# A change to a kernel

A Trainium2 kernel in Tile. Each change is traced through the code before it is run; then its result is given, and at the end why.

## The inputs

From the reference program:

~~~python
D_MODEL = 1024
BATCH = 1
SEQ = 256
DEPTH = 2
HEAD_DIM = 64
ROPE_DIM = HEAD_DIM // 4
ROPE_THETA = 500000.0
RMS_EPS = 1e-6
Q_BLOCK = 128
NEG_INF = -1e30
POS_BIG = 1e30
MOBA_HEADS = 6
MOBA_BLOCK = 256
MOBA_TOPK = 3
NSA_HEADS = 4
NSA_CMP_LEN = 32
NSA_CMP_STRIDE = 16
NSA_CMP_HIDDEN = 4 * HEAD_DIM
NSA_SLC_BLOCK = 64
NSA_SLC_TOPN = 16
NSA_WINDOW = 512
FOX_HEADS = 6
N_BRANCH = 3
MOBA_W = MOBA_HEADS * HEAD_DIM
NSA_W = NSA_HEADS * HEAD_DIM
FOX_W = FOX_HEADS * HEAD_DIM
IN_SPLITS = (MOBA_W,) * 4 + (NSA_W,) + (HEAD_DIM,) * 6 + (3 * NSA_HEADS, NSA_W) + (FOX_W,) * 3 + (FOX_HEADS, FOX_W, N_BRANCH * D_MODEL)
IN_COLS = sum(IN_SPLITS)
ATTN_SCALE = HEAD_DIM ** -0.5
kernel_name = "hybrid_moba_nsa_fox_gated"
_drawn_inputs = setup_inputs
def setup_inputs(seed: int = 0) -> dict:
    key = jax.random.key(seed)
    ks = jax.random.split(key, 16)
    f32 = jnp.float32
    def nrm(k, shape, scale):
        return jax.random.normal(k, shape, f32) * scale
    cmp_in = NSA_CMP_LEN * HEAD_DIM
    return {
        'x': nrm(ks[0], (BATCH, SEQ, D_MODEL), 1.0),
        'norm_g': 1.0 + nrm(ks[1], (DEPTH, D_MODEL), 0.02),
        'w_in': nrm(ks[2], (DEPTH, D_MODEL, IN_COLS), D_MODEL ** -0.5),
        'b_f': 3.0 + nrm(ks[3], (DEPTH, FOX_HEADS), 0.5),
        'b_gate': nrm(ks[4], (DEPTH, N_BRANCH * D_MODEL), 0.01),
        'moba_qk_g': 1.0 + nrm(ks[5], (DEPTH, 2, HEAD_DIM), 0.02),
        'nsa_q_g': 1.0 + nrm(ks[6], (DEPTH, HEAD_DIM), 0.02),
        'nsa_k_g': 1.0 + nrm(ks[7], (DEPTH, 3, HEAD_DIM), 0.02),
        'fox_qk_g': 1.0 + nrm(ks[8], (DEPTH, 2, HEAD_DIM), 0.02),
        'cmp_pe': nrm(ks[9], (DEPTH, 2, NSA_CMP_LEN, HEAD_DIM), 0.1),
        'cmp_w1': nrm(ks[10], (DEPTH, 2, cmp_in, NSA_CMP_HIDDEN), cmp_in ** -0.5),
        'cmp_w2': nrm(ks[11], (DEPTH, 2, NSA_CMP_HIDDEN, HEAD_DIM), NSA_CMP_HIDDEN ** -0.5),
        'w_up_moba': nrm(ks[12], (DEPTH, MOBA_W, D_MODEL), MOBA_W ** -0.5),
        'w_up_nsa': nrm(ks[13], (DEPTH, NSA_W, D_MODEL), NSA_W ** -0.5),
        'w_up_fox': nrm(ks[14], (DEPTH, FOX_W, D_MODEL), FOX_W ** -0.5),
        'w_out': nrm(ks[15], (DEPTH, D_MODEL, D_MODEL), D_MODEL ** -0.5),
    }
def setup_inputs(seed=0):
    import zlib
    import numpy as np
    out = dict(_drawn_inputs(seed))
    spreads = {}
    factors = {'norm_g': 6.865,
     'b_gate': 8.0,
     'moba_qk_g': 8.0,
     'nsa_q_g': 8.0,
     'nsa_k_g': 8.0,
     'fox_qk_g': 8.0,
     'cmp_pe': 4.179}
    for name, (base, spread) in spreads.items():
        noise = np.random.default_rng([zlib.crc32(name.encode()), seed]).standard_normal(out[name].shape)
        drawn = base * np.exp(spread * noise) if base else spread * noise
        out[name] = __import__('jax').numpy.asarray(drawn.astype(out[name].dtype))
    for name, factor in factors.items():
        out[name] = (out[name] * factor).astype(out[name].dtype)
    return out
~~~

## The kernel

This version passes the check below. Parts that the changes do not touch are left out, as marked.

~~~python
from contextlib import ExitStack
import numpy as np
import concourse.bass as bass
import concourse.tile as tile
from concourse import mybir
from concourse._compat import with_exitstack
F32 = mybir.dt.float32
F32R = mybir.dt.float32r
AF = mybir.ActivationFunctionType
ALU = mybir.AluOpType
AX = mybir.AxisListType
PSUM = bass.MemoryType.PSUM
S, D, L, HD = 256, 1024, 2, 64
KD = D // 128
NT = S // 128
EPS = 1e-6
THETA = 500000.0
SCALE = HD ** -0.5
MH, NH, FH = 6, 4, 6
CL, CS, CH = 32, 16, 256
NCMP = (S - CL) // CS + 1
NEG = -1e30
BIG = 3e38
C_MQ, C_MK, C_MV, C_MZ = 0, 384, 768, 1152
C_NQ, C_KW = 1536, 2048
C_FQ, C_FK, C_FV, C_FF = 2444, 2828, 3212, 3596
C_GL = 3986
K_TRI, K_MASK, K_CMASK, K_CM01 = 0, 128, 384, 448
K_COS, K_SIN, K_CROPE, K_SEL, K_E = 512, 544, 576, 608, 640
K_GCOL, K_PET, K_W2, K_END = 648, 664, 728, 1240
R_G, R_BF, R_NC, R_END = 0, 256, 268, 396
def shape_tables():
    t = np.arange(S)
    inv = (np.float32(THETA) ** (-np.arange(0, 16, 2, dtype=np.float32) / np.float32(16))).astype(np.float32)
    def rope(pos):
        ang = (pos.astype(np.float32)[:, None] * inv[None, :]).astype(np.float32).astype(np.float64)
        c, s = np.cos(ang), np.sin(ang)
        return (np.concatenate([c, c], 1).astype(np.float32),
                np.concatenate([-s, s], 1).astype(np.float32))
# ... lines 40 to 55 left out
    for kv in range(2):
        for part in range(2):
            for j in range(NCMP):
                k[(kv * 2 + part) * 16 + j, K_SEL + kv * NCMP + j] = 1.0
    for h in range(FH):
        k[h::32, K_E + h] = 1.0
    return k
def lay_out(inputs):
    big = ("x", "w_in", "b_gate", "cmp_w1", "w_up_moba", "w_up_nsa", "w_up_fox", "w_out")
    a = {n: np.ascontiguousarray(inputs[n]) for n in big}
    a["first"] = np.concatenate([np.eye(128, dtype=np.float32), inputs["norm_g"].reshape(L * KD, 128).T], 1)
    gains = np.concatenate([inputs[n].reshape(-1, HD) for n in ("moba_qk_g", "nsa_q_g", "nsa_k_g", "fox_qk_g")], 0)
    a["small"] = np.concatenate([
# ... lines 69 to 76 left out
def trunk(ctx, tc, x, w_in, b_gate, cmp_w1, w_up_moba, w_up_nsa, w_up_fox, w_out, first_d, small_d, row_d, out):
    nc = tc.nc
    V, A, G, T = nc.vector, nc.scalar, nc.gpsimd, nc.tensor
    HEADS, STAG, SECOND, LAG_S, LAG_P, LAG_B, PV = 2, 2.0, 2.0, 3.5, 2.0, 3.0, 0.1
    ctx.enter_context(tc.manual_schedule(engines={mybir.EngineType.PE}))
    const = ctx.enter_context(tc.tile_pool(name="const", bufs=1))
    lay = ctx.enter_context(tc.tile_pool(name="lay", bufs=1))
    pgs = ctx.enter_context(tc.tile_pool(name="pgs", bufs=18))
    wst = ctx.enter_context(tc.tile_pool(name="wst", bufs=3))
    wsp = ctx.enter_context(tc.tile_pool(name="wsp", bufs=6))
    wk = ctx.enter_context(tc.tile_pool(name="wk", bufs=2))
    sm = ctx.enter_context(tc.tile_pool(name="sm", bufs=2))
    pacc = ctx.enter_context(tc.tile_pool(name="pacc", bufs=4, space=PSUM))
    pat = ctx.enter_context(tc.tile_pool(name="pat", bufs=3, space=PSUM))
    po = ctx.enter_context(tc.tile_pool(name="po", bufs=1, space=PSUM))
    first = const.tile([128, 144], F32, name="first")
    nc.sync.dma_start(first, first_d)
    ident, ngc = first[:, 0:128], first[:, 128:144]
    xs = [const.tile([128, D], F32, name=f"x{t}") for t in range(NT)]
    def load_x(t):
        for h in range(2):
            c = slice(h * 512, h * 512 + 512)
            nc.sync.dma_start(xs[t][:, c], x[0, t * 128:(t + 1) * 128, c])
    load_x(0)
    tabs = const.tile([128, K_END], F32, name="tabs")
    row = const.tile([128, R_END], F32, name="row")
    ones1 = const.tile([128, 128], F32, name="ones1")
    zer = const.tile([128, 1], F32, name="zer")
    gcol = tabs[:, K_GCOL:K_GCOL + 16]
    peT = tabs[:, K_PET:K_PET + L * CL].rearrange("p (l i) -> p l i", l=L)
    w2s = tabs[:, K_W2:K_END].rearrange("p (l v c d) -> p l v c d", l=L, v=2, c=2)
# ... lines 108 to 110 left out
    selr = const.tile([128, FH], F32R, name="selr")
    cpos = const.tile([128, S], F32R, name="cpos")
    cneg = const.tile([128, S], F32R, name="cneg")
    tri = tabs[:, K_TRI:K_TRI + 128]
    def bcast(src, off, *dims):
        return bass.AP(tensor=src.tensor, offset=src.offset + off, ap=[list(d) for d in dims])
    def small_loads():
        nc.sync.dma_start(tabs[:, K_COS:K_W2], small_d[:, K_COS:K_W2])
        nc.sync.dma_start(row, bcast(row_d, 0, (0, 128), (1, R_END)))
    def later_loads():
        nc.sync.dma_start(tabs[:, 0:K_COS], small_d[:, 0:K_COS])
        nc.sync.dma_start(tabs[:, K_W2:K_END], small_d[:, K_W2:K_END])
    def gain_row(key, l):
        base, step = {"mq": (0, 2), "mk": (1, 2), "nq": (4, 1), "nc": (6, 3), "ns": (7, 3),
                      "nw": (8, 3), "fq": (12, 2), "fk": (13, 2)}[key]
        return base + l * step
    def late_consts():
        V.memset(ones1, 1.0)
        G.memset(zer, 0.0)
        for s in (0, 64):
            V.memset(gcol[s:s + 16, 0:12], 1.0)
        G.tensor_copy(selr, tabs[:, K_E:K_E + FH])
    def zero_csums():
        G.tensor_copy(cpos, zer.to_broadcast([128, S]))
        G.tensor_copy(cneg, zer.to_broadcast([128, S]))
    nosync = mybir.DependencyInfo(mybir.DependencyClass.NoSync, mybir.DependencyReason.DATA)
    def after(i, others):
        for o in others:
            tc.add_manual_dep(i.ins, o.ins.name, nosync, reason="one table set after the other")
    clock = [0.0]
    running, waiting = [], []
    last_head = [-100.0]
    def unit(gen, deps=(), lag=1.5, limit=None):
        u = {"gen": gen, "deps": list(deps), "lag": lag, "limit": limit, "at": 0.0, "done": None}
        waiting.append(u)
        return u
    def advance(u):
        try:
            u["at"] = clock[0] + next(u["gen"])
        except StopIteration:
            u["done"] = clock[0]
            running.remove(u)
    def tick(us):
        clock[0] += us
        for u in list(running):
            if u["at"] <= clock[0]:
                advance(u)
        held = False
        for u in list(waiting):
            if u["limit"] and held:
                continue
            if any(d["done"] is None or d["done"] + u["lag"] > clock[0] for d in u["deps"]):
                held = held or u["limit"] is not None
                continue
            if u["limit"]:
                if sum(r["limit"] is not None for r in running) >= u["limit"] or clock[0] < last_head[0] + STAG:
                    held = True
                    continue
                last_head[0] = clock[0]
            waiting.remove(u)
            running.append(u)
            advance(u)
    def finish(*us):
        while any(u["done"] is None for u in us):
            tick(0.25)
    AHEAD = 6
    tiles = []
    used = [0]
    def chunk(blocks, n):
        out_ = []
        for block in blocks:
            kk = max(b for _, b, _ in block)
            st = {"block": block, "n": n, "kk": kk}
            m = 1024 // n
            for k in range(0, kk, m):
                w_ = {"st": st, "k": k, "m": min(m, kk - k), "at": len(tiles)}
                tiles.append(w_)
                out_ += [(w_, i) for i in range(w_["m"])]
        return out_
    def split(w_):
        st = w_["st"]
        n, kk = st["n"], st["kk"]
        if "t" not in st:
            st["t"] = wst.tile([128, 2048], F32, name="st")
            v = st["t"][:, 0:kk * n].rearrange("p (k n) -> p k n", n=n)
            for a, b, src in st["block"]:
                if isinstance(src, tuple):
                    for r, s_ in src:
                        nc.sync.dma_start(v[r, a:b], s_)
                else:
                    nc.sync.dma_start(v[:, a:b], src)
        c = w_["m"] * n
        sv = st["t"][:, w_["k"] * n:w_["k"] * n + c]
        wh = wsp.tile([128, 1024], F32R, name="wh")
        wl = wsp.tile([128, 1024], F32R, name="wl")
        w_["h"], w_["l"] = wh[:, 0:c], wl[:, 0:c]
        m = n if w_["at"] == 0 else c
        for i in range(0, c, m):
            h = w_["h"][:, i:i + m]
            A.activation(h, sv[:, i:i + m], AF.Copy)
            V.tensor_tensor(w_["l"][:, i:i + m], sv[:, i:i + m], h.bitcast(F32), op=ALU.subtract)
    def prefetch(to):
        while used[0] < min(to, len(tiles)):
            split(tiles[used[0]])
            used[0] += 1
    def part(p, oldest=None):
        w_, i = p
        prefetch((w_ if oldest is None else oldest[0])["at"] + AHEAD)
        n = w_["st"]["n"]
        return w_["h"][:, i * n:(i + 1) * n], w_["l"][:, i * n:(i + 1) * n]
    def rows_of(w, k0, k1, c0, n):
        return w[k0 * 128:k1 * 128, c0:c0 + n].rearrange("(k p) n -> p k n", p=128)
    def cols(w, c0, n):
        return chunk([[(0, 4, rows_of(w, 0, 4, c0, n))], [(0, 4, rows_of(w, 4, 8, c0, n))]], n)
    def mm3(ps, sh, sl, wh, wl, first, last):
        T.matmul(ps, sh, wh, start=first, stop=False)
        T.matmul(ps, sh, wl, start=False, stop=False)
        T.matmul(ps, sl, wh, start=False, stop=last)
    def new_acc():
        return [pacc.tile([128, 512], F32, name="acc") for _ in range(NT)]
    def dense(ps, act, parts, n, half=0, ks=None, order=None, oldest=None):
        whole = ks is not None or len(parts) == KD
        ks = list(ks) if ks is not None else [half * 4 + i for i in range(len(parts))]
        for i, t in order or [(i, t) for i in range(len(parts)) for t in range(NT)]:
            h, lo = part(parts[i], oldest and (oldest if t < NT - 1 else parts[i]))
            k = ks[i]
            first = i == 0 if whole else k == 0
            last = i == len(parts) - 1 if whole else k == KD - 1
            mm3(ps[t][:, 0:n], act[t][0][:, k, :], act[t][1][:, k, :], h, lo, first, last)
            tick(3 * n * 0.00042)
    def rsqrt(dst, src, mul, shape, pre=()):
        def tile_(nm):
            a = sm.tile([128, 16], F32, name=nm)[0:shape[0]]
            if len(shape) == 3:
                return a.rearrange("p (a b) -> p a b", a=shape[1])[:, :, 0:shape[2]]
            return a[:, 0:shape[1]]
        v, y, a = tile_("rs_v"), tile_("rs_y"), tile_("rs_a")
        V.tensor_scalar(v, src, mul, EPS, op0=ALU.mult, op1=ALU.add)
        after(A.activation(y, v, AF.Ln), pre)
        A.activation(y, y, AF.Exp, scale=-0.5)
        V.scalar_tensor_tensor(a, v, -0.5, y, op0=ALU.mult, op1=ALU.mult)
        V.tensor_tensor(a, a, y, op=ALU.mult)
        V.scalar_tensor_tensor(dst, a, 1.5, y, op0=ALU.add, op1=ALU.mult)
    def new_T():
        return [(pgs.tile([128, KD, 128], F32R, name="hT", tag="page"),
                 pgs.tile([128, KD, 128], F32R, name="lT", tag="page")) for _ in range(NT)]
    def transpose_split(dst, k0, blocks, gains=None, eng=V):
        n = len(blocks)
        h, lo = dst[0][:, k0:k0 + n, :], dst[1][:, k0:k0 + n, :]
        ps = pat.tile([128, 512], F32, name="at")
        p3 = ps[:, 0:n * 128].rearrange("p (k c) -> p k c", k=n)
        for k in range(n):
            T.transpose(p3[:, k, :], blocks[k], ident)
        if gains is not None:
            f = wk.tile([128, 4, 128], F32, name="tmp", bufs=4)[:, 0:n]
# ... lines 266 to 268 left out
        eng.tensor_tensor(lo, p3, h.bitcast(F32), op=ALU.subtract)
    def blocks_of(a, k0, n):
        return [a[:, k * 128:(k + 1) * 128] for k in range(k0, k0 + n)]
    state = {"sigs": []}
    turn = [0, 0, 0.0]
    def layer(l):
        w = w_in[l]
        sh = {}
        exps, sigs = [], []
        def begin():
            sh["pre"] = A.preload_act_table_set("natural_log_exp_and_others")
            after(sh["pre"], state["sigs"])
            sh["om"] = [pgs.tile([128, D], F32, name=f"om{i}", tag="page") for i in range(NT)]
            sh["ssq"] = sm.tile([128, NT], F32, name="ssq")
            sh["hT"] = new_T()
            sh["z"] = [pgs.tile([128, D], F32, name=f"z{t}", tag="page") for t in range(NT)]
        def start(t):
            yield 1.2 if l else 0
            for g in range(2):
                transpose_split(sh["hT"][t], g * 4, blocks_of(xs[t], g * 4, 4),
                                ngc[:, l * KD + g * 4:l * KD + g * 4 + 4], G if l == 0 and t == 0 else V)
                yield 0.1
        def start_r():
            for t in range(NT):
                A.activation(sh["om"][t], xs[t], AF.Square, accum_out=sh["ssq"][:, t:t + 1])
            sh["r"] = lay.tile([128, NT], F32, name="rt")
            rsqrt(sh["r"], sh["ssq"], 1.0 / D, (128, NT), [sh["pre"]])
        def rope_tables():
            sh["rtab"] = {}
            for key in ("nq", "ns", "nw", "mq", "mk"):
                g = gbc[:, gain_row(key, l), :]
                rt = lay.tile([128, NT, 2, 16], F32, name="rtab_" + key)
# ... lines 301 to 303 left out
                G.tensor_tensor(rt[:, :, 1, 0:8], sv[:, :, 0:8],
                                g[:, None, 8:16].to_broadcast([128, NT, 8]), op=ALU.mult)
                G.tensor_tensor(rt[:, :, 1, 8:16], sv[:, :, 8:16],
                                g[:, None, 0:8].to_broadcast([128, NT, 8]), op=ALU.mult)
                sh["rtab"][key] = rt
        def evac(ps, t, col, n, dst):
            A.activation(dst, ps[t][:, col:col + n], AF.Copy, scale=sh["r"][:, t:t + 1])
        def sumsq(ss, ps, t, col, nh, h0=0):
            sq = wk.tile([128, 384], F32, name="sq", bufs=1)[:, 0:nh * HD]
            A.activation(sq, ps[t][:, col:col + nh * HD], AF.Square, scale=sh["r"][:, t:t + 1])
            V.tensor_reduce(ss[:, t, h0:h0 + nh], sq.rearrange("p (h d) -> p h d", d=HD), axis=AX.X, op=ALU.add)
        def head_factors(ss, nh):
            rr = sm.tile([128, NT, 8], F32, name="rr")[:, :, 0:nh]
            rsqrt(rr, ss[:, :, 0:nh], 1.0 / HD, (128, NT, nh))
            V.tensor_tensor(rr, rr, sh["r"][:, :, None].to_broadcast([128, NT, nh]), op=ALU.mult)
            return rr
        def rope(q, key, t, nh):
            tab = sh["rtab"][key]
            a = wk.tile([128, 6, 16], F32, name="rp_a")[:, 0:nh]
            b = wk.tile([128, 6, 16], F32, name="rp_b")[:, 0:nh]
            G.tensor_tensor(a, q[:, :, 0:16], tab[:, t, 0, :][:, None, :].to_broadcast([128, nh, 16]), op=ALU.mult)
            G.tensor_tensor(b[:, :, 0:8], q[:, :, 8:16],
                            tab[:, t, 1, 0:8][:, None, :].to_broadcast([128, nh, 8]), op=ALU.mult)
            G.tensor_tensor(b[:, :, 8:16], q[:, :, 0:8],
                            tab[:, t, 1, 8:16][:, None, :].to_broadcast([128, nh, 8]), op=ALU.mult)
            G.tensor_tensor(q[:, :, 0:16], a, b, op=ALU.add)
        def to_cols(q, dst, t, pairs, key):
            ps = pat.tile([128, 512], F32, name="at")
            p3 = ps[:, 0:pairs * 128].rearrange("p (k c) -> p k c", k=pairs)
            qf = q.rearrange("p h d -> p (h d)")
            for k in range(pairs):
                T.transpose(p3[:, k, :], qf[:, k * 128:(k + 1) * 128], ident)
            gr = gain_row(key, l)
            A.activation(dst[:, :, t * 128:(t + 1) * 128], p3, AF.Copy, scale=gcol[:, gr:gr + 1])
        def heads_scaled(ps, rr, col, nh, key):
            res = []
            for t in range(NT):
                q = wk.tile([128, 6, HD], F32, name="qn", bufs=4)[:, 0:nh]
                res.append(q)
                V.tensor_tensor(q, ps[t][:, col:col + nh * HD].rearrange("p (h d) -> p h d", d=HD),
                                rr[:, t, 0:nh][:, :, None].to_broadcast([128, nh, HD]), op=ALU.mult)
                if key in sh["rtab"]:
                    rope(q, key, t, nh)
            return res
        def shared_scaled(ps, col, rr, i, key):
            res = []
            for t in range(NT):
                q = wk.tile([128, 6, HD], F32, name="qn", bufs=4)[:, 0:2]
                res.append(q)
                V.tensor_scalar(q, ps[t][:, col:col + HD][:, None, :].to_broadcast([128, 2, HD]),
                                rr[:, t, i:i + 1], None, op0=ALU.mult)
                rope(q, key, t, 2)
            return res
        def new_ss():
            return sm.tile([128, NT, 8], F32, name="ss")
        def qk_post(key):
            ps = sh["ps_" + key]
            sh["T_" + key] = pgs.tile([128, 3, S], F32, name="qkT", tag="page")
            ss = new_ss()
            for t in range(NT):
                sumsq(ss, ps, t, 0, 6)
            qs = heads_scaled(ps, head_factors(ss, 6), 0, 6, key)
            yield 9.0
            for t in range(NT):
                to_cols(qs[t], sh["T_" + key], t, 3, key)
                yield 0.2
        def v_post(key):
            ps = sh["ps_" + key]
            sh[key] = pgs.tile([128, NT, 384], F32, name="v", tag="page")
            for t in range(NT):
                evac(ps, t, 0, 384, sh[key][:, t, :])
            yield 0
        def attend(qT, kTf, vf, h, bank, hb, rsum, bias=False):
            lo = (h % 2) * HD
            wait = in_turn()
            ps = pat.tile([128, 512], F32, name="at")
            p = wk.tile([128, 384], F32, name="p", bufs=4)
            pt = wk.tile([128, 384], F32, name="pt", bufs=3)
            keys = [(t, 128 * (t + 1), ps[:, t * 128:t * 128 + 128 * (t + 1)]) for t in range(NT)]
            for t, nk, sp in keys:
                qs = slice(t * 128, (t + 1) * 128)
                T.matmul(sp, qT[lo:lo + HD, h // 2, qs], kTf(lo)[:, 0:nk], start=True, stop=not bias)
                if bias:
                    r = slice(lo, lo + 38)
                    T.matmul(sp, selr[r, h:h + 1].to_broadcast([38, 128]), cneg[r, 0:nk], start=False, stop=False)
                    T.matmul(sp, cpos[r, qs], selr[r, h:h + 1].to_broadcast([38, nk]), start=False, stop=True)
                if t < NT - 1:
                    yield None
            for t, nk, sp in keys:
                u = p[:, t * 128:t * 128 + nk]
                nm = sm.tile([128, 1], F32, name="nm", bufs=4)
                V.tensor_tensor_reduce(out=u, in0=sp, in1=tabs[:, K_MASK + 256 - nk:K_MASK + 256],
                                       scale=-SCALE, scalar=BIG, op0=ALU.add, op1=ALU.min, accum_out=nm)
                exps.append(A.activation(u, u, AF.Exp, bias=nm, scale=-1.0,
                                         accum_out=rsum[:, t, hb:hb + 1]))
            yield LAG_S
            pts = pat.tile([128, 512], F32, name="at")
            for s in range(3):
                T.transpose(pts[:, s * 128:(s + 1) * 128], p[:, s * 128:(s + 1) * 128], ident)
            V.tensor_copy(pt, pts[:, 0:384])
            yield LAG_P
            yield from wait(hb == 0)
            bank = bank()
            T.matmul(bank[:, 0, hb, :], pt[:, 0:128], vf(0), start=True, stop=True)
            yield PV
            T.matmul(bank[:, 1, hb, :], pt[:, 128:256], vf(0), start=True, stop=False)
            yield PV
            T.matmul(bank[:, 1, hb, :], pt[:, 256:384], vf(1), start=False, stop=True)
            turn[1] += 1
        def new_bank(nh):
            b = po.tile([128, 512], F32, name="o")
            return b[:, 0:NT * nh * HD].rearrange("p (t h d) -> p t h d", t=NT, h=nh)
        def in_turn():
            me = turn[0]
            turn[0] += 1
            def wait(first):
                while turn[1] != me or (first and clock[0] < turn[2]):
                    yield 0.2
            return wait
        def group(nh, head, close):
            g = {}
            def bank():
                if "bank" not in g:
                    g["bank"] = new_bank(nh)
                return g["bank"]
            def run(i):
                if i == 0:
                    g["rsum"] = sm.tile([128, NT, 4], F32, name="rsum")[:, :, 0:nh]
                yield from head(i, bank, g["rsum"])
                if i == nh - 1:
                    close(g["bank"], g["rsum"])
                    turn[2] = clock[0] + LAG_B
            return [run(i) for i in range(nh)]
        def pairs(heads, deps):
            def both(hs):
                due = {}
                while len(due) < len(hs):
                    for i, h in enumerate(hs):
                        if i not in due:
                            lag = next(h)
                            if lag is not None:
                                due[i] = clock[0] + lag + i * SECOND
                while due:
                    i = min(due, key=due.get)
                    yield max(0.0, due[i] - clock[0])
                    try:
                        due[i] = clock[0] + next(hs[i])
                    except StopIteration:
                        del due[i]
            return [unit(both(heads[i:i + 2]), deps, 1.5, HEADS) for i in range(0, len(heads), 2)]
        def heads3(q, k, v, g, zc, bias):
            def head(h3, bank, rsum):
                h = g * 3 + h3
                return attend(sh["T_" + q], lambda lo: sh["T_" + k][lo:lo + HD, h // 2, :],
                              lambda kt: sh[v][:, kt, h * HD:(h + 1) * HD], h, bank, h3, rsum, bias)
            def close(bank, rsum):
                V.reciprocal(rsum, rsum)
                for t in range(NT):
                    V.tensor_tensor(sh["om"][t][:, zc + g * 192:zc + g * 192 + 192].rearrange("p (h d) -> p h d", d=HD),
                                    bank[:, t], rsum[:, t, :, None].to_broadcast([128, 3, HD]), op=ALU.mult)
            return group(3, head, close)
        def gated(bank, rsum, b, first=False):
            V.reciprocal(rsum, rsum)
            V.tensor_tensor(rsum, rsum, sh["ng"].rearrange("p t (h b) -> p t h b", b=3)[:, :, :, b], op=ALU.mult)
            for t in range(NT):
                o = sh["om"][t][:, 384:640].rearrange("p (h d) -> p h d", d=HD)
                g = rsum[:, t, :, None].to_broadcast([128, NH, HD])
                if first:
                    V.tensor_tensor(o, bank[:, t], g, op=ALU.mult)
                else:
                    tmp = wk.tile([128, 512], F32, name="tmp", bufs=4)
                    o1 = tmp[:, 0:256].rearrange("p (h d) -> p h d", d=HD)
                    V.tensor_tensor(o1, bank[:, t], g, op=ALU.mult)
                    G.tensor_tensor(o, o, o1, op=ALU.add)
        def nsa_heads(b, v):
            def head(h, bank, rsum):
                return attend(sh["nqT"], lambda lo: sh["kT2"][lo:lo + HD, b, :], lambda kt: sh[v][:, kt, :],
                              h, bank, h, rsum)
            return group(4, head, lambda bank, rsum: gated(bank, rsum, b + 1, b == 0))
        def post_a():
            ps = sh["ps_a"]
            sh["nqT"] = lay.tile([128, 2, S], F32, name="nqT")
            sh["kT2"] = lay.tile([128, 2, S], F32, name="kT2")
            sh["kv"] = lay.tile([128, NT, 128], F32, name="kv")
            sh["vsl"] = lay.tile([128, NT, HD], F32, name="vsl")
            ss = new_ss()
            for t in range(NT):
                evac(ps, t, 256, 128, sh["kv"][:, t, :])
                sumsq(ss, ps, t, 0, 4)
                sumsq(ss, ps, t, 384, 1, h0=4)
                evac(ps, t, 448, HD, sh["vsl"][:, t, :])
            rr = head_factors(ss, 5)
            qs = heads_scaled(ps, rr, 0, 4, "nq")
            ks = shared_scaled(ps, 384, rr, 4, "ns")
            yield 10.0
            for t in range(NT):
                to_cols(qs[t], sh["nqT"], t, 2, "nq")
                yield 0.2
            yield 3.0
            for t in range(NT):
                to_cols(ks[t], sh["kT2"][:, 0:1], t, 1, "ns")
                yield 0.2
        def post_b():
            ps = sh["ps_b"]
            sh["vw"] = lay.tile([128, NT, HD], F32, name="vw")
            sh["ng"] = lay.tile([128, NT, 12], F32, name="ng")
            ss = new_ss()
            for t in range(NT):
                sumsq(ss, ps, t, 0, 1)
                evac(ps, t, 64, HD, sh["vw"][:, t, :])
                evac(ps, t, 128, 12, sh["ng"][:, t, :])
                evac(ps, t, 140, 256, sh["z"][t][:, 384:640])
            ks = shared_scaled(ps, 0, head_factors(ss, 1), 0, "nw")
            ng = sh["ng"]
            A.activation(ng, ng, AF.Exp, scale=-1.0)
            V.tensor_scalar(ng, ng, 1.0, None, op0=ALU.add)
            V.reciprocal(ng, ng)
            yield 8.0
            for t in range(NT):
                to_cols(ks[t], sh["kT2"][:, 1:2], t, 1, "nw")
                yield 0.2
        def cmp_tokens():
            Z = sh["Z"]
            yield 2.0
            ps = pat.tile([128, 512], F32, name="at")
            for t in range(NT):
                T.transpose(ps[:, t * 128:(t + 1) * 128], sh["kv"][:, t, :], ident)
            for v in range(2):
                zf = wk.tile([128, 16, 16], F32, name="zf", bufs=1)
                V.tensor_tensor(zf, ps[:, 0:S].rearrange("p (a b) -> p a b", b=16),
                                peT[:, l, v * 16:v * 16 + 16][:, None, :].to_broadcast([128, 16, 16]), op=ALU.add)
                for kv in range(2):
                    r = slice(kv * 64, kv * 64 + 64)
                    zh = Z[v][r, :, 2 * kv, :].rearrange("p o b -> p b o")
                    zl = Z[v][r, :, 2 * kv + 1, :].rearrange("p o b -> p b o")
                    A.activation(zh, zf[r], AF.Copy)
                    V.tensor_tensor(zl, zf[r], zh.bitcast(F32), op=ALU.subtract)
        def cmp_zeros():
            sh["Z"] = [pgs.tile([128, 16, 4, 16], F32R, name=f"Z{v}", tag="page") for v in range(2)]
            for z_ in sh["Z"]:
                for r, k in ((slice(0, 64), 2), (slice(64, 128), 0)):
                    G.tensor_copy(z_[r, :, k:k + 2, :], zer[r][:, :, None, None].to_broadcast([64, 16, 2, 16]))
        def load_w1(i):
            src = tuple((slice(kv * 64, kv * 64 + 64),
                         cmp_w1[l, kv, i * 8 * HD:(i + 1) * 8 * HD, :].rearrange("(i d) n -> d i n", d=HD))
                        for kv in range(2))
            return chunk([[(0, 8, src)]], CH)
        def mm_w1(b, ps):
            if b == 0:
                sh["U"] = po.tile([128, 512], F32, name="o")
            U = sh["U"][0:63, 0:CH]
# ... lines 555 to 563 left out
        def cmp_post():
            Us = wk.tile([64, CH], F32, name="zf", bufs=1)
            A.activation(Us[0:63], sh["U"][0:63, 0:CH], AF.Copy)
            yield 1.8
            ps = pat.tile([128, 512], F32, name="at")
# ... lines 569 to 572 left out
            sg = sm.tile([128, 2, 30], F32, name="sg")
            hs = sm.tile([128, 2, 30], F32, name="hs")
# ... lines 575 to 579 left out
            ps = pat.tile([128, 512], F32, name="at")
# ... lines 581 to 584 left out
            kc = sm.tile([16, 2, HD], F32, name="kc")[0:NCMP]
            vc = sm.tile([16, HD], F32, name="vc")[0:NCMP]
            ssc = sm.tile([16, 1], F32, name="ssc")[0:NCMP]
            rsc = sm.tile([16, 1], F32, name="rsc")[0:NCMP]
            jk = sm.tile([16, HD], F32, name="jk")[0:NCMP]
# ... lines 590 to 594 left out
            ra = sm.tile([16, 2, 16], F32, name="ra")[0:NCMP]
            rb = sm.tile([16, 2, 16], F32, name="rb")[0:NCMP]
# ... lines 597 to 601 left out
            kcb = lay.tile([128, 2, 32], F32, name="kcb")
            vcb = lay.tile([128, 4, HD], F32, name="vcb")
# ... lines 604 to 608 left out
            ps = pat.tile([128, 512], F32, name="at")
# ... lines 610 to 613 left out
        def cmp_heads():
            wait = in_turn()
            wc = lay.tile([128, NT, 4], F32, name="wc")
            ucs, pcs = [], []
            for t in range(NT):
                ps = pat.tile([128, 512], F32, name="at")
# ... lines 620 to 623 left out
                uc = wk.tile([128, 4, 32], F32, name="uc")
                mc = sm.tile([128, 4], F32, name="mc")
# ... lines 626 to 635 left out
            for t in range(NT):
                pt = pat.tile([128, 512], F32, name="at")
                T.transpose(pt[:, 0:128], ucs[t].rearrange("p h j -> p (h j)"), ident)
                pc = wk.tile([128, 128], F32, name="pc")
                V.tensor_copy(pc, pt[:, 0:128])
                pcs.append(pc)
            yield LAG_P
            yield from wait(True)
            turn[1] += 1
            bank = new_bank(4)
# ... lines 646 to 650 left out
        def fz_post():
            ps = sh["ps_fz"]
            xf = sm.tile([128, NT, FH], F32, name="xf")
            mn = sm.tile([128, NT, FH], F32, name="mn")
            e = sm.tile([128, NT, FH], F32, name="e")
            d = sm.tile([128, NT, FH], F32, name="d")
            y = sm.tile([128, NT, FH], F32, name="y")
# ... lines 658 to 660 left out
            V.tensor_scalar(mn, xf, 0.0, None, op0=ALU.min)
            V.scalar_tensor_tensor(e, mn, 2.0, xf, op0=ALU.mult, op1=ALU.subtract)
            exps.append(A.activation(e, e, AF.Exp))
            for t in range(NT):
                evac(ps, t, FH, 384, sh["z"][t][:, 640:1024])
            V.tensor_scalar(d, e, 2.0, None, op0=ALU.add)
            V.reciprocal(d, d)
# ... lines 668 to 673 left out
            V.tensor_tensor(y, y, e, op=ALU.mult)
            V.tensor_tensor(y, mn, y, op=ALU.subtract)
            yield 8.0
            ps = pat.tile([128, 512], F32, name="at")
            T.matmul(ps[0:FH, 0:128], y[:, 0, :], tri, start=True, stop=True)
            T.matmul(ps[0:FH, 128:256], y[:, 0, :], ones1, start=True, stop=False)
            T.matmul(ps[0:FH, 128:256], y[:, 1, :], tri, start=False, stop=True)
            cs = sm.tile([FH, S], F32, name="cs", bufs=1)
            A.activation(cs, ps[0:FH, 0:S], AF.Copy, scale=1.0 / SCALE)
            V.tensor_copy(cpos[0:FH], cs)
            hi = cpos[0:FH].bitcast(F32)
            for r in (0, 64):
                if r:
                    A.activation(cpos[r:r + FH], hi, AF.Copy)
                V.tensor_tensor(cpos[r + 32:r + 32 + FH], cs, hi, op=ALU.subtract)
                A.activation(cneg[r:r + FH], hi, AF.Copy, scale=-1.0)
                V.tensor_tensor(cneg[r + 32:r + 32 + FH], hi, cs, op=ALU.subtract)
        def load_gl(c):
            return cols(w, C_GL + c * 512, 512)
        def mm_gl(c, parts):
            bg = wk.tile([128, 512], F32, name="tmp", bufs=4)
            nc.sync.dma_start(bg, bcast(b_gate, l * 3 * D + c * 512, (0, 128), (1, 512)))
            ps = new_acc()
            dense(ps, sh["hT"], parts, 512)
            b, n = divmod(c, 2)
            if c == 0:
                sh["gl"] = [[None] * 3 for _ in range(NT)]
            for t in range(NT):
                if n == 0:
                    sh["gl"][t][b] = pgs.tile([128, D], F32, name=f"gl{t}", tag="page")
                V.scalar_tensor_tensor(sh["gl"][t][b][:, n * 512:(n + 1) * 512], ps[t],
                                       sh["r"][:, t:t + 1], bg, op0=ALU.mult, op1=ALU.add)
        def gate_out(c):
            if c == 0:
                sh["oT"] = new_T()
            for t in range(NT):
                s_ = wk.tile([128, 512], F32, name="tmp", bufs=4)
                zc = sh["z"][t][:, c * 512:(c + 1) * 512]
                oc = sh["om"][t][:, c * 512:(c + 1) * 512]
                i = A.activation(s_, zc, AF.Sigmoid)
                after(i, exps)
                sigs.append(i)
                G.tensor_tensor(zc, zc, s_, op=ALU.mult)
                V.tensor_tensor(oc, oc, zc, op=ALU.mult)
            yield 5.8
            for t in range(NT):
                transpose_split(sh["oT"][t], c * 4, blocks_of(sh["om"][t], c * 4, 4))
                yield 0.2
        def gate_sig(b):
            for t in range(NT):
                i = A.activation(sh["gl"][t][b], sh["gl"][t][b], AF.Sigmoid)
                after(i, exps)
                sigs.append(i)
            yield 0
        def load_up(n):
            c = n * 512
            return chunk([
                [(0, 3, rows_of(w_up_moba[l], 0, 3, c, 512)), (3, 4, rows_of(w_up_nsa[l], 0, 1, c, 512))],
                [(0, 1, rows_of(w_up_nsa[l], 1, 2, c, 512)), (1, 4, rows_of(w_up_fox[l], 0, 3, c, 512))]], 512)
        def mm_up(n, parts):
            if n == 0:
                sh["mg"] = [pgs.tile([128, D], F32, name=f"mg{t}", tag="page") for t in range(NT)]
                sh["mT"] = new_T()
            for b, (k0, k1) in enumerate(((0, 3), (3, 5), (5, 8))):
                ps = new_acc()
                dense(ps, sh["oT"], parts[k0:k1], 512, ks=range(k0, k1))
                for t in range(NT):
# ... lines 741 to 744 left out
                    else:
                        tmp = wk.tile([128, 512], F32, name="tmp", bufs=4)
                        V.tensor_tensor(tmp, ps[t], g, op=ALU.mult)
                        (G if b == 1 else V).tensor_tensor(m, m, tmp, op=ALU.add)
        def merged_T(n):
            yield 3.0
            for t in range(NT):
                transpose_split(sh["mT"][t], n * 4, blocks_of(sh["mg"][t], n * 4, 4))
                yield 0.2
        def load_out():
            wo = w_out[l]
            return [chunk([[(0, 4, rows_of(wo, 4 * kh, 4 * kh + 4, n * 512, 512))]], 512)
                    for kh in range(2) for n in range(2)]
        def mm_out(parts, between):
            acc = [new_acc() for _ in range(2)]
            pieces = {(n, t): [(acc[n][t], 0, 512)] for n in range(2) for t in range(NT)}
            if l == L - 1:
                pieces[1, NT - 1] = [(acc[1][NT - 1], 0, 256), (pat.tile([128, 512], F32, name="at"), 256, 512)]
            def steps(kh, n, t, piece):
                ps, c0, c1 = piece
                for i in range(4):
                    h, lo = part(parts[kh * 2 + n][i], parts[2][0] if kh and not t else None)
                    k = kh * 4 + i
                    mm3(ps[:, 0:c1 - c0], sh["mT"][t][0][:, k, :], sh["mT"][t][1][:, k, :], h[:, c0:c1], lo[:, c0:c1],
                        k == 0, k == KD - 1)
                    tick(3 * (c1 - c0) * 0.00042)
# ... lines 771 to 785 left out
        PROJ = {"a": (C_NQ, 512), "b": (C_KW, 396), "mq": (C_MQ, 384), "mk": (C_MK, 384), "mv": (C_MV, 384),
                "mz": (C_MZ, 384), "fq": (C_FQ, 384), "fk": (C_FK, 384), "fv": (C_FV, 384), "fz": (C_FF, 390)}
        ORDER = ["a0", "a1", "mv0", "mv1", "b0", "w0", "b1", "mq0", "w1", "mq1", "w2", "mz0", "mz1", "w3",
# ... lines 789 to 802 left out
        def mm(o, starts=None):
            name = o[:-1]
            if name == "w":
                return mm_w1(int(o[-1]), parts[o])
            n, h = PROJ[name][1], int(o[-1])
            if h == 0:
                sh["ps_" + name] = new_acc()
            dense(sh["ps_" + name], sh["hT"], parts[o], n, h)
        def mm_first(starts):
            ps = sh["ps_a"] = new_acc()
            for t in range(NT):
                finish(starts[t])
                for h in range(2):
                    dense(ps, sh["hT"], parts[f"a{h}"], 512, h,
                          order=[(i, t) for i in range(4)], oldest=parts["a0"][0])
        def z_post():
            for t in range(NT):
                evac(sh["ps_mz"], t, 0, 384, sh["z"][t][:, 0:384])
            yield 0
# ... lines 822 to 895 left out
    def start(ly, t):
        if t == 0:
            ly["begin"]()
        starts.append(unit(ly["start"](t), starts[-1:], 1.5 if ly is layers[0] else 0.0))
# ... lines 900 to 909 left out
def kernel(**inputs):
    import concourse.bacc as bacc
    from concourse.bass_utils import run_bass_kernel_spmd
    arrays = {f"in_{n}_dram": np.ascontiguousarray(a) for n, a in lay_out(inputs).items()}
    nc = bacc.Bacc("TRN2", target_bir_lowering=False, num_devices=1)
    args = [nc.dram_tensor(n, a.shape, mybir.dt.from_np(a.dtype), kind="ExternalInput").ap()
            for n, a in arrays.items()]
    args.append(nc.dram_tensor("out_0_dram", (1, S, D), F32, kind="ExternalOutput").ap())
    with tile.TileContext(nc) as tc:
        trunk(tc, *args)
    r = run_bass_kernel_spmd(nc, [arrays], core_ids=[0])
    return r.results[0]["out_0_dram"]
~~~

## The check

Each version is built for the chip and then run in the instruction-level simulator with its race detector on. The run must end, and the outputs must be finite and agree with the reference within bounds. A version can fail by a data race, a semaphore race, a deadlock, NaN or inf, wrong values, a read of memory that it has not written, or a refusal by the build. The simulator fills memory that was never written with NaN and refuses most reads of bytes that still belong to an earlier tile. Tile gives a tile its slot at its first write; tiles of one tag take their slots in the order in which the code first writes them, while other ready work may be reordered; a deadlock over slots is found when the kernel is built. The race detector takes semaphore waits and drains, with what follows from them, as order. Queue order serves between TensorE's matmuls and transposes, except in the row-tile case below; on another engine it does not order a compute instruction's write after an earlier compute instruction's read, whatever the distance. It also counts as data races, when nothing orders them, two engines on one PSUM bank and 32-partition quadrant, reads included; two matmuls from different row tiles of one tiling mode into one bank and quadrant; and two Pool instructions in which different Q7 cores both read or both write the same 16 partitions, the cores being counted from each operand's start partition. A wait on an engine's compute instruction covers its earlier compute instructions. Most reads of SBUF or PSUM bytes last written under another tensor's name are refused, padding included.

## Change 1, to the kernel above

~~~diff
--- before.py
+++ after.py
@@ -77,13 +77,15 @@
 def trunk(ctx, tc, x, w_in, b_gate, cmp_w1, w_up_moba, w_up_nsa, w_up_fox, w_out, first_d, small_d, row_d, out):
     nc = tc.nc
     V, A, G, T = nc.vector, nc.scalar, nc.gpsimd, nc.tensor
+    AHEAD, PAGES, LAG_K = 4, 12, 4.0
     HEADS, STAG, SECOND, LAG_S, LAG_P, LAG_B, PV = 2, 2.0, 2.0, 3.5, 2.0, 3.0, 0.1
     ctx.enter_context(tc.manual_schedule(engines={mybir.EngineType.PE}))
     const = ctx.enter_context(tc.tile_pool(name="const", bufs=1))
     lay = ctx.enter_context(tc.tile_pool(name="lay", bufs=1))
-    pgs = ctx.enter_context(tc.tile_pool(name="pgs", bufs=18))
+    pgs = ctx.enter_context(tc.tile_pool(name="pgs", bufs=PAGES))
+    qkp = ctx.enter_context(tc.tile_pool(name="qkp", bufs=6))
     wst = ctx.enter_context(tc.tile_pool(name="wst", bufs=3))
-    wsp = ctx.enter_context(tc.tile_pool(name="wsp", bufs=6))
+    wsp = ctx.enter_context(tc.tile_pool(name="wsp", bufs=AHEAD))
     wk = ctx.enter_context(tc.tile_pool(name="wk", bufs=2))
     sm = ctx.enter_context(tc.tile_pool(name="sm", bufs=2))
     pacc = ctx.enter_context(tc.tile_pool(name="pacc", bufs=4, space=PSUM))
@@ -173,7 +175,6 @@
     def finish(*us):
         while any(u["done"] is None for u in us):
             tick(0.25)
-    AHEAD = 6
     tiles = []
     used = [0]
     def chunk(blocks, n):
@@ -327,14 +328,35 @@
             G.tensor_tensor(b[:, :, 8:16], q[:, :, 0:8],
                             tab[:, t, 1, 8:16][:, None, :].to_broadcast([128, nh, 8]), op=ALU.mult)
             G.tensor_tensor(q[:, :, 0:16], a, b, op=ALU.add)
-        def to_cols(q, dst, t, pairs, key):
+        def cols_of(q, pairs, key):
             ps = pat.tile([128, 512], F32, name="at")
             p3 = ps[:, 0:pairs * 128].rearrange("p (k c) -> p k c", k=pairs)
             qf = q.rearrange("p h d -> p (h d)")
             for k in range(pairs):
                 T.transpose(p3[:, k, :], qf[:, k * 128:(k + 1) * 128], ident)
             gr = gain_row(key, l)
-            A.activation(dst[:, :, t * 128:(t + 1) * 128], p3, AF.Copy, scale=gcol[:, gr:gr + 1])
+            return p3, gcol[:, gr:gr + 1]
+        def halves(a, t):
+            v = a[:, :, t * 128:(t + 1) * 128].rearrange("p (k a) c -> p k a c", a=2)
+            return [(slice(i * 64, i * 64 + 64), slice(64 - i * 64, 128 - i * 64), v[:, :, i, :]) for i in range(2)]
+        def q_cols(q, dst, t, pairs, key):
+            p3, g = cols_of(q, pairs, key)
+            for r, o, d in halves(dst, t):
+                A.activation(d[r], p3[r], AF.Copy, scale=g[r])
+                V.scalar_tensor_tensor(d[o], p3[r], g[r], d[r].bitcast(F32), op0=ALU.mult, op1=ALU.subtract)
+            return p3, g
+        def k_cols(k, hi, lo, t, pairs, key):
+            p3, g = cols_of(k, pairs, key)
+            for (r, o, d), (_, _, e) in zip(halves(hi, t), halves(lo, t)):
+                A.activation(d[r], p3[r], AF.Copy, scale=g[r])
+                V.scalar_tensor_tensor(e[r], p3[r], g[r], d[r].bitcast(F32), op0=ALU.mult, op1=ALU.subtract)
+                A.activation(d[o], p3[r], AF.Copy, scale=g[r])
+                G.tensor_copy(e[o], e[r].bitcast(F32))
+        def shared_cols(k, b, t, key):
+            p3, g = cols_of(k, 1, key)
+            d, e = [sh[n][:, b, t * 128:(t + 1) * 128] for n in ("kh2", "kl2")]
+            A.activation(d, p3[:, 0, :], AF.Copy, scale=g)
+            V.scalar_tensor_tensor(e, p3[:, 0, :], g, d.bitcast(F32), op0=ALU.mult, op1=ALU.subtract)
         def heads_scaled(ps, rr, col, nh, key):
             res = []
             for t in range(NT):
@@ -358,14 +380,17 @@
             return sm.tile([128, NT, 8], F32, name="ss")
         def qk_post(key):
             ps = sh["ps_" + key]
-            sh["T_" + key] = pgs.tile([128, 3, S], F32, name="qkT", tag="page")
+            sh["T_" + key] = [qkp.tile([128, 6, S], F32R, name="qkT") for _ in range(1 + (key[1] == "k"))]
             ss = new_ss()
             for t in range(NT):
                 sumsq(ss, ps, t, 0, 6)
             qs = heads_scaled(ps, head_factors(ss, 6), 0, 6, key)
             yield 9.0
             for t in range(NT):
-                to_cols(qs[t], sh["T_" + key], t, 3, key)
+                if key[1] == "k":
+                    k_cols(qs[t], *sh["T_" + key], t, 3, key)
+                else:
+                    q_cols(qs[t], *sh["T_" + key], t, 3, key)
                 yield 0.2
         def v_post(key):
             ps = sh["ps_" + key]
@@ -373,8 +398,7 @@
             for t in range(NT):
                 evac(ps, t, 0, 384, sh[key][:, t, :])
             yield 0
-        def attend(qT, kTf, vf, h, bank, hb, rsum, bias=False):
-            lo = (h % 2) * HD
+        def attend(q, ks, vf, h, bank, hb, rsum, bias=False):
             wait = in_turn()
             ps = pat.tile([128, 512], F32, name="at")
             p = wk.tile([128, 384], F32, name="p", bufs=4)
@@ -382,11 +406,12 @@
             keys = [(t, 128 * (t + 1), ps[:, t * 128:t * 128 + 128 * (t + 1)]) for t in range(NT)]
             for t, nk, sp in keys:
                 qs = slice(t * 128, (t + 1) * 128)
-                T.matmul(sp, qT[lo:lo + HD, h // 2, qs], kTf(lo)[:, 0:nk], start=True, stop=not bias)
+                T.matmul(sp, q[:, qs], ks[0][:, 0:nk], start=True, stop=False)
+                T.matmul(sp, q[:, qs], ks[1][:, 0:nk], start=False, stop=not bias)
                 if bias:
-                    r = slice(lo, lo + 38)
-                    T.matmul(sp, selr[r, h:h + 1].to_broadcast([38, 128]), cneg[r, 0:nk], start=False, stop=False)
-                    T.matmul(sp, cpos[r, qs], selr[r, h:h + 1].to_broadcast([38, nk]), start=False, stop=True)
+                    r = slice(0, 70)
+                    T.matmul(sp, selr[r, h:h + 1].to_broadcast([70, 128]), cneg[r, 0:nk], start=False, stop=False)
+                    T.matmul(sp, cpos[r, qs], selr[r, h:h + 1].to_broadcast([70, nk]), start=False, stop=True)
                 if t < NT - 1:
                     yield None
             for t, nk, sp in keys:
@@ -450,11 +475,11 @@
                         due[i] = clock[0] + next(hs[i])
                     except StopIteration:
                         del due[i]
-            return [unit(both(heads[i:i + 2]), deps, 1.5, HEADS) for i in range(0, len(heads), 2)]
+            return [unit(both(heads[i:i + 2]), deps, LAG_K, HEADS) for i in range(0, len(heads), 2)]
         def heads3(q, k, v, g, zc, bias):
             def head(h3, bank, rsum):
                 h = g * 3 + h3
-                return attend(sh["T_" + q], lambda lo: sh["T_" + k][lo:lo + HD, h // 2, :],
+                return attend(sh["T_" + q][0][:, h, :], [a[:, h, :] for a in sh["T_" + k]],
                               lambda kt: sh[v][:, kt, h * HD:(h + 1) * HD], h, bank, h3, rsum, bias)
             def close(bank, rsum):
                 V.reciprocal(rsum, rsum)
@@ -477,13 +502,15 @@
                     G.tensor_tensor(o, o, o1, op=ALU.add)
         def nsa_heads(b, v):
             def head(h, bank, rsum):
-                return attend(sh["nqT"], lambda lo: sh["kT2"][lo:lo + HD, b, :], lambda kt: sh[v][:, kt, :],
+                return attend(sh["nqs"][:, h, :], [sh[n][:, b, :] for n in ("kh2", "kl2")], lambda kt: sh[v][:, kt, :],
                               h, bank, h, rsum)
             return group(4, head, lambda bank, rsum: gated(bank, rsum, b + 1, b == 0))
         def post_a():
             ps = sh["ps_a"]
             sh["nqT"] = lay.tile([128, 2, S], F32, name="nqT")
-            sh["kT2"] = lay.tile([128, 2, S], F32, name="kT2")
+            sh["nqs"] = lay.tile([128, NH, S], F32R, name="nqs")
+            for n in ("kh2", "kl2"):
+                sh[n] = lay.tile([128, 2, S], F32R, name=n)
             sh["kv"] = lay.tile([128, NT, 128], F32, name="kv")
             sh["vsl"] = lay.tile([128, NT, HD], F32, name="vsl")
             ss = new_ss()
@@ -497,11 +524,12 @@
             ks = shared_scaled(ps, 384, rr, 4, "ns")
             yield 10.0
             for t in range(NT):
-                to_cols(qs[t], sh["nqT"], t, 2, "nq")
+                p3, g = q_cols(qs[t], sh["nqs"], t, 2, "nq")
+                A.activation(sh["nqT"][:, :, t * 128:(t + 1) * 128], p3, AF.Copy, scale=g)
                 yield 0.2
             yield 3.0
             for t in range(NT):
-                to_cols(ks[t], sh["kT2"][:, 0:1], t, 1, "ns")
+                shared_cols(ks[t], 0, t, "ns")
                 yield 0.2
         def post_b():
             ps = sh["ps_b"]
@@ -520,7 +548,7 @@
             V.reciprocal(ng, ng)
             yield 8.0
             for t in range(NT):
-                to_cols(ks[t], sh["kT2"][:, 1:2], t, 1, "nw")
+                shared_cols(ks[t], 1, t, "nw")
                 yield 0.2
         def cmp_tokens():
             Z = sh["Z"]
@@ -682,12 +710,9 @@
             A.activation(cs, ps[0:FH, 0:S], AF.Copy, scale=1.0 / SCALE)
             V.tensor_copy(cpos[0:FH], cs)
             hi = cpos[0:FH].bitcast(F32)
-            for r in (0, 64):
-                if r:
-                    A.activation(cpos[r:r + FH], hi, AF.Copy)
-                V.tensor_tensor(cpos[r + 32:r + 32 + FH], cs, hi, op=ALU.subtract)
-                A.activation(cneg[r:r + FH], hi, AF.Copy, scale=-1.0)
-                V.tensor_tensor(cneg[r + 32:r + 32 + FH], hi, cs, op=ALU.subtract)
+            V.tensor_tensor(cpos[32:32 + FH], cs, hi, op=ALU.subtract)
+            A.activation(cneg[0:FH], hi, AF.Copy, scale=-1.0)
+            V.tensor_tensor(cneg[32:32 + FH], hi, cs, op=ALU.subtract)
         def load_gl(c):
             return cols(w, C_GL + c * 512, 512)
         def mm_gl(c, parts):
~~~

### Trace

1. The hunks in order.
 - Constants: `AHEAD, PAGES, LAG_K = 4, 12, 4.0`. `pgs` goes from 18 to `PAGES` slots, a pool `qkp` with 6 slots is added, and `wsp` goes from 6 to `AHEAD` per tag. The old `AHEAD = 6` is removed.
 - `to_cols` becomes `cols_of`, `halves`, `q_cols`, `k_cols` and `shared_cols`. They read an `at` bank and write F32R tiles.
 - `qk_post`: `T_*` becomes one or two [128, 6, 256] F32R tiles in `qkp`.
 - `attend`: two K=128 matmuls per key range; the bias rows become 0:70.
 - `pairs` takes `LAG_K`; `heads3` and `nsa_heads` take new operands.
 - `post_a` and `post_b`: `nqs`, `kh2` and `kl2` in `lay`; `kT2` is dropped and `nqT` kept.
 - `fz_post`: rows 64 and up of `cpos` and `cneg` are no longer rewritten.

2. Score arithmetic. For head 2k, `r` is 0:64 and `o` is 64:128; for head 2k+1 they swap. `A.activation(d[r], p3[r], AF.Copy, scale=g[r])` writes the rounded q, and the following `scalar_tensor_tensor` writes the remainder into `d[o]`. `k_cols` puts the rounded k in both halves of `hi` and the remainder in both halves of `lo`. `q[:, qs]` against `ks[0]` gives qh·kh + ql·kh, and against `ks[1]` gives qh·kl + ql·kl. All four products are present, in one group with `start=True` on the first matmul only. For NSA, `shared_scaled` broadcasts k twice (`to_broadcast([128, 2, HD])`), so the transposed block already holds k in both halves. The values are right.

3. Are the bytes all written before the read? In `hi` for even heads, 0:64 comes from `d[r]` and 64:128 from `d[o]`; odd heads mirror this. `lo` gets `e[r]` from V and `e[o]` from `G.tensor_copy`. With `pairs=3`, k runs over 0, 1, 2 and i over 0, 1, covering heads 0 to 5. In `nqs`, `pairs=2` covers 4 heads. Both t are written. `kh2` and `kl2` get index 0 in `post_a` and index 1 in `post_b`. Every read region has a writer under the same name.

4. Operand legality. The new V instruction has one PSUM tensor, one SBUF tensor and an SBUF pointer scalar. `g[r]` and `d[r]` start in the same quadrant, and only the output is shifted, by 64 partitions. It takes one PSUM tensor input, which the Trainium skill's PSUM page allows. The Pool copy touches only SBUF.
   For Pool races, the i=0 copy reads 0:64 and writes 64:128 of the even heads, and the i=1 copy uses the odd heads. The written bytes are disjoint, and so are the read bytes. The i=0 and i=1 copies also read different partitions and write different partitions, and copies of one i start alike, so no pair of new copies collides.

5. Bias. `r = slice(0, 70)` takes `selr` rows h, 32+h and 64+h, all 1 by `k[h::32, K_E + h] = 1.0`. Could row 64+h count the prefix sum twice? `fz_post` no longer writes rows 64 to 69, and `zero_csums` filled all 128 rows with zero, so that row adds zero. 70 rows need the full-height row tile, like the K=128 matmuls before them, so no second row tile writes the bank. Closed.

6. Weight slots. `prefetch(at + 4)` splits through tile at+3, so the slot it takes belonged to tile at-1. The old code had the same relation with 6 and 6. Does `mm_first` need more? a0 has 2 tiles (m = 1024/512 = 2) and a1 has 2. With `oldest=parts["a0"][0]`, at t=0 the call is `prefetch(0+4)`: tiles 0 to 3, exactly enough. At t=1, i=2, at=1 asks for tile 4, whose slot is tile 0's, and its last matmuls are already issued. In `mm_out`, `parts[2][0]` plus 4 covers the two chunks of kh=1. Its loop order is partly left out.

7. Pages. Per layer: om 2, hT 4, z 2 make 8; `mv` and `fv` make 10; Z takes 2 for a while; the first `gl` pair makes 12. The second pair needs the pages of `mv` and `fv`. With om, z, hT and four `gl` pages live, the third pair waits for hT; that is possible, since c=4 and c=5 use all four `pacc` banks and hT ends with c=5. `mm_up` holds oT 4 + gl 6 + mg 2 = 12, and `mT` waits for `gl` pages that come free during n=1 while `merged_T(0)` holds two of three `pat` banks. Whether heads come early enough for `mv` and `fv` depends on order lines left out. No cycle is shown.

8. Space, growth first. `pgs` loses 6·4096 = 24576 and `wsp` loses 2·2·4096 = 16384. `qkp` adds 6·6144 = 36864. `lay` adds 4096 (`nqs`) and 2·2048 (`kh2`, `kl2`), less 2048 (`kT2`). The net is +2048 bytes per partition. The Trainium skill's SBUF page gives 224 KiB less 16 KiB of DMA scratch, about 208 KiB, or 212992 bytes. The old total must be formed.

9. The sum in bytes, printed tiles only, unpadded.
 - const: 576 + 8192 + 4960 + 1584 + 512 + 4 + 24 + 1024 + 1024 = 17900.
 - `pgs` 12·4096 = 49152, running 67052.
 - `qkp` 36864, running 103916.
 - `wst` 3·8192 = 24576, running 128492.
 - `wsp` 2·4·4096 = 32768, running 161260.
 - wk: tmp 8192, sq 1536, rp_a and rp_b 1536, qn 6144, p 6144, pt 4608, zf 1024, uc 1024, pc 1024 = 31232, running 192492.
 - lay: rt 8, five rtab 1280, nqT 2048, nqs 4096, kh2 and kl2 4096, kv 1024, vsl 512, vw 512, ng 96, kcb 256, vcb 1024, wc 32 = 14984, running 207476.
 - sm: rs_* 384, ssq 16, rr 128, ss 128, nm 16, rsum 64, sg 480, hs 480, kc 1024, vc 512, ssc and rsc 16, jk 512, ra and rb 512, mc 32, five fz tiles 480, cs 1024 = 5808, running 213284.
 That is 292 bytes above 212992. The same sum for the old kernel is 211236, which fits.

10. Could the sum be too high? Shared names were counted once (`tmp`, `zf`, `page`), and 16-partition tiles still cost their bytes on every partition. Rounding small tiles to 32 bytes adds 604, giving 213888, while the old kernel becomes 211840 and still fits. Left-out tiles can only raise the total. The remaining doubt is that the limit is stated as "≈208 KiB".

11. Weighing. The arithmetic, written bytes, row tiles and weight slots close. Page order is a possible deadlock resting on unseen lines. The printed tiles alone pass the usable partition size by 292 to 896 bytes, independent of schedule and met at allocation. The forecast is a refusal by the build for lack of SBUF space.

Verdict before the run: the build refuses it (chance of passing: 24 in 100).

### Result

The version was refused by the build.

~~~text
ValueError: Not enough space for pool "sm" with 6.1875 kb per partition, max_allocated=0 in MemoryType.SB. There was 5.15625 kb per partition left
  Pool allocated at kernel.py:90
  line 944, in kernel: trunk(tc, *args)
~~~

## Trying a fix

Steps 9 and 10 found this overrun. The message's 6.1875 kb for `sm` is 6336 bytes and 5.15625 kb left is 5280, so 1056 are missing. Single slots for `sg`, `kc`, `vc` and `jk`, used once per layer, return 256 + 512 + 256 + 256 = 1280.

~~~diff
--- before.py
+++ after.py
@@ -599,5 +599,5 @@
                          tabs[0:63, K_SEL:K_SEL + 30], start=True, stop=True)
             hid = ps[:, 0:64].rearrange("p (c j) -> p c j", c=2)[:, :, 0:30]
-            sg = sm.tile([128, 2, 30], F32, name="sg")
+            sg = sm.tile([128, 2, 30], F32, name="sg", bufs=1)
             hs = sm.tile([128, 2, 30], F32, name="hs")
             A.activation(sg, hid, AF.Exp, scale=-1.0)
@@ -611,9 +611,9 @@
                     T.matmul(ps[0:NCMP, kv * HD:(kv + 1) * HD], hs[:, c, kv * NCMP:(kv + 1) * NCMP],
                              w2s[:, l, kv, c, :], start=c == 0, stop=c == 1)
-            kc = sm.tile([16, 2, HD], F32, name="kc")[0:NCMP]
-            vc = sm.tile([16, HD], F32, name="vc")[0:NCMP]
+            kc = sm.tile([16, 2, HD], F32, name="kc", bufs=1)[0:NCMP]
+            vc = sm.tile([16, HD], F32, name="vc", bufs=1)[0:NCMP]
             ssc = sm.tile([16, 1], F32, name="ssc")[0:NCMP]
             rsc = sm.tile([16, 1], F32, name="rsc")[0:NCMP]
-            jk = sm.tile([16, HD], F32, name="jk")[0:NCMP]
+            jk = sm.tile([16, HD], F32, name="jk", bufs=1)[0:NCMP]
             A.activation(vc, ps[0:NCMP, HD:2 * HD], AF.Copy)
             A.activation(jk, ps[0:NCMP, 0:HD], AF.Square, accum_out=ssc)
~~~

`sm` falls from 6336 to 5056 bytes, below the 5280 available, with 224 to spare. Each of the four tiles is made once per layer, so the second layer only waits for uses that the first layer finishes by itself. The space error hid any deadlock over the 12 slots of `pgs`, where the order of heads and gates rests on left-out lines. That, and the new Pool copies, are the main remaining risks. Chance of passing: 66 in 100.

The patched version deadlocked.

~~~text
DeadlockException: Deadlock detected!
Tile wh_2498 (needed by I-2500, InstActivation from kernel.py::211) is waiting for a slot of tag 'wh' (without tag= or offset=, a tile's tag is its name) of pool 'wsp' (bufs=4); all of that tag's slots are held by wh_2368, wh_2392, wh_2435, wh_2451.
Tile lT_2400 (needed by I-2467, InstTensorTensor from kernel.py::270) is waiting for a slot of tag 'page' of pool 'pgs' (bufs=12); all of that tag's slots are held by gl0_1859, gl0_2162, gl0_2384, gl1_1861, gl1_2164, gl1_2386, hT_107, hT_109, hT_2399, lT_108, lT_110, om1_105.
Tile at_2485 (needed by I-2486, InstMatmult from kernel.py::264) is waiting for a slot of tag 'at' (without tag= or offset=, a tile's tag is its name) of pool 'pat' (bufs=3); all of that tag's slots are held by at_2461, at_2468, at_2478.
[cut]
~~~

### A second try, on top of the first

The space fault is gone; the page deadlock it hid now shows. `pgs` holds six `gl`, layer 0's four `hT`/`lT` pages, `om1_105` and `hT_2399`: 12. `lT_2400` and `hT_2399` are likely `oT` from `gate_out`. The subtraction I-2467 cannot read out its bank without that page, so the three `at` banks stay held and the transpose I-2486 waits. TensorE runs in written order, so the last gate matmuls, likely behind it, never free `hT`; `wh_2498` then waits for split weights. The change set this off with `PAGES` 12 in place of 18. Another page costs 4096 bytes and only 224 are spare. `qkp` has six slots of 6144 bytes, idle after the heads' score matmuls, so the four 4096-byte `oT` tiles go there.

~~~diff
--- before.py
+++ after.py
@@ -253,7 +253,7 @@
         V.tensor_tensor(a, a, y, op=ALU.mult)
         V.scalar_tensor_tensor(dst, a, 1.5, y, op0=ALU.add, op1=ALU.mult)
-    def new_T():
-        return [(pgs.tile([128, KD, 128], F32R, name="hT", tag="page"),
-                 pgs.tile([128, KD, 128], F32R, name="lT", tag="page")) for _ in range(NT)]
+    def new_T(pool=pgs, tag="page"):
+        return [(pool.tile([128, KD, 128], F32R, name="hT", tag=tag),
+                 pool.tile([128, KD, 128], F32R, name="lT", tag=tag)) for _ in range(NT)]
     def transpose_split(dst, k0, blocks, gains=None, eng=V):
         n = len(blocks)
@@ -731,5 +731,5 @@
         def gate_out(c):
             if c == 0:
-                sh["oT"] = new_T()
+                sh["oT"] = new_T(qkp, "qkT")
             for t in range(NT):
                 s_ = wk.tile([128, 512], F32, name="tmp", bufs=4)
~~~

Space is unchanged, since 4096 bytes fit a 6144-byte slot. At the blocked point `pgs` now needs six `gl`, four `hT`/`lT` and two `om`, exactly 12, and in `mm_up` six `gl`, two `mg` and four `mT`, again 12. The `oT` tiles wait only for score matmuls, likely all queued earlier. A page cycle in layer 1, whose order is left out, or a race among the new Pool copies could still show. Chance of passing: 68 in 100.

The patched version passed the check.

The build accepting the version confirms both cures: 1280 bytes returned, and `oT` out of `pgs`. It was not run on a chip. The patch gives up the second slots of `sg`, `kc`, `vc` and `jk`, and lets `oT` wait for idle `qkp` slots. The lines that order gates and heads are left out, so that `oT` is the waiting tile and that the last gate matmuls stand behind I-2486 are inferences, which the passing run fits but does not show step by step. The second try's "two `om`" at the blocked point is one too many: the first try's message lists only `om1_105`, so the other `om` page was already free. Twelve is the need just before that release, and the fit stands. No other printed place needs mending.

## Why change 1 failed

Two limits decide the case. All SBUF pools opened together have to fit in one partition; by the build's own figures the passing kernel had 992 bytes spare, and the change adds 2048.

The second limit is slots. A tile's first write waits for a free slot of its tag, and TensorE keeps its written order. A wait is therefore fatal when the release lies behind a TensorE instruction that itself waits for the stalled write. That rule comes from the check's terms and the manual schedule of TensorE.

Before the change, `pgs` had 18 slots. At the blocked point the message lists six `gl`, four `hT`/`lT` and one `om`; with four `oT` pages that is 15. Even with the second `om` and both `z` pages still live it is 18, so once the heads' pages are free `oT` did not have to wait for `hT`. With 12 it did.

On a chip. The build refuses this version, so no program exists and nothing reaches a chip.

The trace in hindsight. The forecast was right, by the right cause. Steps 8 to 10 decided it.

Recounted, the growth of 2048 holds, as do 207476 before `sm` and 5808 in `sm`. Rounding each tile to 32 bytes adds 528 to `sm`, giving exactly the message's 6336, and 76 to the earlier pools; together these are step 10's 604.

The true overrun is 1056, or 160 above step 10's 896. The source of the 160 is not printed. A limit of 212992 with 160 bytes of left-out tiles fits, and so does a limit lower by 160, so the figures do not settle the doubt over "≈208 KiB".

Step 7 named page order as the open risk, and the first try's run made it real. Its claim that the third `gl` pair waits for `hT` did not hold there: all six `gl` pages and layer 0's four `hT`/`lT` pages were held together. It did not count `oT` beside a live `hT`, which is where the cycle closed. The patched version keeps 12 pages and builds without a slot deadlock, because `oT` no longer draws on them.

To carry over. When a change trades slots between SBUF pools in a nearly full kernel, add up the net growth per partition and then the whole total, rounding each small tile to 32 bytes; here 2048 bytes of growth met 992 spare. Then recount the live tiles of every tag that lost slots at each overlap of phases, because a space refusal can hide a deadlock over those slots.
